# A change to a kernel

A Trainium2 kernel in Tile. Each change is traced through the code before it is run; then its result is given, and at the end why.

## The inputs

From the reference program:

~~~python
D_MODEL = 2048
BATCH = 1
SEQ = 256
DEPTH = 2
N_A = DEPTH // 2
N_B = DEPTH - N_A
MIX_W = D_MODEL
MEM_HEADS = 4
MEM_HEAD_DIM = 128
MEM_W = MEM_HEADS * MEM_HEAD_DIM
CHUNK = 128
G_HEADS = 12
G_DIM = 128
G_W = G_HEADS * G_DIM
MLA_HEADS = 12
NOPE_DIM = 128
ROPE_DIM = 64
V_DIM = 128
Q_RANK = 512
KV_RANK = 512
Q_BLOCK = 128
ROPE_THETA = 10000.0
D_FF = 5632
CONV_W = 3
EPS = 1e-6
kernel_name = "yoco_gmlp_mla_memxattn_convffn"
_drawn_inputs = setup_inputs
def setup_inputs(seed: int = 0) -> dict:
    key = jax.random.key(seed)
    ks = jax.random.split(key, 26)
    def nrm(k, shape, scale):
        return jax.random.normal(k, shape, jnp.float32) * scale
    def gain(k, shape):
        return 1.0 + 0.05 * jax.random.normal(k, shape, jnp.float32)
    D = D_MODEL
    return {
        "x": nrm(ks[0], (BATCH, SEQ, D), 1.0),
        "mem": nrm(ks[1], (BATCH, 256, D), 1.0),
        "positions": (jnp.arange(SEQ, dtype=jnp.int32)[None, :]
                      + jax.random.randint(ks[2], (BATCH, 1), 0, 1024, dtype=jnp.int32)),
        "g_mix": gain(ks[3], (DEPTH, D)),
        "g_ffn": gain(ks[4], (DEPTH, D)),
        "g_final": gain(ks[5], (D,)),
        "w_in_a": nrm(ks[6], (N_A, D, 2 * G_W + MEM_W), D ** -0.5),
        "g_v": gain(ks[7], (N_A, G_W)),
        "w_sp": nrm(ks[8], (N_A, G_HEADS, CHUNK, CHUNK), CHUNK ** -0.5),
        "b_sp": 1.0 + 0.1 * jax.random.normal(ks[9], (N_A, G_HEADS, CHUNK), jnp.float32),
        "g_kv": gain(ks[10], (D,)),
        "w_kv_a": nrm(ks[11], (D, KV_RANK + ROPE_DIM), D ** -0.5),
        "g_kv_lat": gain(ks[12], (KV_RANK,)),
        "w_in_b": nrm(ks[13], (N_B, D, Q_RANK + MEM_W), D ** -0.5),
        "g_q_lat": gain(ks[14], (N_B, Q_RANK)),
        "w_uq": nrm(ks[15], (N_B, Q_RANK, MLA_HEADS * (NOPE_DIM + ROPE_DIM)), Q_RANK ** -0.5),
        "w_uk": nrm(ks[16], (N_B, KV_RANK, MLA_HEADS, NOPE_DIM), KV_RANK ** -0.5),
        "w_uv": nrm(ks[17], (N_B, KV_RANK, MLA_HEADS, V_DIM), KV_RANK ** -0.5),
        "g_mem": gain(ks[18], (DEPTH, D)),
        "w_mem_kv": nrm(ks[19], (DEPTH, D, 2 * MEM_W), D ** -0.5),
        "w_out": nrm(ks[20], (DEPTH, MIX_W, D), MIX_W ** -0.5),
        "w_ffn_up": nrm(ks[21], (DEPTH, D, 2 * D_FF), D ** -0.5),
        "conv_w": nrm(ks[22], (DEPTH, CONV_W, 2 * D_FF), CONV_W ** -0.5),
        "conv_b": nrm(ks[23], (DEPTH, 2 * D_FF), 0.01),
        "w_ffn_down": nrm(ks[24], (DEPTH, D_FF, D), D_FF ** -0.5),
    }
def setup_inputs(seed=0):
    import zlib
    import numpy as np
    out = dict(_drawn_inputs(seed))
    spreads = {}
    factors = {'g_v': 3.061,
     'g_kv': 5.241,
     'g_kv_lat': 5.228,
     'g_q_lat': 8.0,
     'g_mem': 8.0,
     'conv_b': 6.249}
    for name, (base, spread) in spreads.items():
        noise = np.random.default_rng([zlib.crc32(name.encode()), seed]).standard_normal(out[name].shape)
        drawn = base * np.exp(spread * noise) if base else spread * noise
        out[name] = __import__('jax').numpy.asarray(drawn.astype(out[name].dtype))
    for name, factor in factors.items():
        out[name] = (out[name] * factor).astype(out[name].dtype)
    return out
~~~

## The kernel

This version passes the check below. Parts that the changes do not touch are left out, as marked.

~~~python
import math
from contextlib import ExitStack, nullcontext
import concourse.bass as bass
import concourse.tile as tile
from concourse import mybir
from concourse.masks import make_identity
F32 = mybir.dt.float32
F32R = mybir.dt.float32r
I32 = mybir.dt.int32
BF16 = mybir.dt.bfloat16
AF = mybir.ActivationFunctionType
ALU = mybir.AluOpType
AX = mybir.AxisListType
P = 128
D = 2048
S = 256
NB = D // P
GH = 12
GW = GH * 128
MH = 4
MW = 512
FF = 5632
FB = FF // P
QR = 512
KR = 512
ROPE = 64
HALF = ROPE // 2
THETA = 10000.0
EPS = 1e-6
FF_GROUPS = (4, 4, 3)
PLACE = 19
WARM = 10
def exact_pieces(value, bits, count):
    pieces, rest = [], value
    for _ in range(count):
        e = math.floor(math.log2(rest)) if rest > 0 else 0
        q = 2.0 ** (e - bits + 1)
        p = math.floor(rest / q) * q
        pieces.append(p)
        rest -= p
        if rest <= 0:
            break
    return pieces
def two_pi_pieces(scale, bits, count):
    from fractions import Fraction
    digits = Fraction(
# ... lines 47 to 61 left out
class Pending(list):
    def some(self):
        for f in self.pop(0) if self else ():
            f()
    def ask(self, steps, counts):
        for n in counts:
            self.append(steps[:n])
            steps = steps[n:]
        assert not steps
class Turn:
    def __init__(self, nc, p, small, n):
        self.nc, self.p, self.n = nc, p, n
        self.small = small.rearrange("p (b n c) -> p b n c", b=4, c=32)
    def squares(self, first, count):
        src = self.p[:, first * P : (first + count) * P].rearrange("p (n b c) -> p n b c", n=count, b=4)
        self.nc.vector.transpose(self.small[:, :, first : first + count, :].rearrange("p b n c -> p n b c"), src)
    def place(self, q, b):
        lanes = lambda i: slice(32 * i, 32 * i + 32)
        out = self.p[lanes(b)].rearrange("p (n q c) -> p n q c", n=self.n, q=4)[:, :, q, :]
        self.nc.sync.dma_start(out=out, in_=self.small[lanes(q), b])
    def places(self):
        return [lambda q=q, b=b: self.place(q, b) for q in range(4) for b in range(4)]
class Kernel:
    def __init__(self, ctx, tc, t, out):
        self.tc, self.nc, self.t, self.out = tc, tc.nc, t, out
        self.ctx = ctx
        self.n = 0
        self.pending = Pending()
        pool = lambda name, bufs=1, **k: ctx.enter_context(tc.tile_pool(name=name, bufs=bufs, **k))
        self.cp = pool("cp")
        self.wp = pool("wp")
        self.ap = pool("ap")
        self.ps = pool("ps", 8, space=bass.MemoryType.PSUM)
    def uid(self, s):
        self.n += 1
        return f"{s}_{self.n}"
    def psum(self, dt=F32):
        return self.ps.tile([P, 512], dt, tag="ps", name=self.uid("ps"))
    def tmp(self, pool, shape, tag, bufs=2, dt=F32):
        return pool.tile(shape, dt, tag=tag, name=self.uid(tag), bufs=bufs)
    def chunk(self, src, nk, ncol, gains=None, twice=False, place=PLACE):
        nc, n = self.nc, nk * ncol
        raw = self.wp.tile([P, 1024], F32, tag="raw", name=self.uid("raw"), bufs=4)
        hi = self.wp.tile([P, 1088], F32R, tag="whi", name=self.uid("whi"), bufs=4)
        lo = self.wp.tile([P, 1088], F32R, tag="wlo", name=self.uid("wlo"), bufs=4)
        hi, lo = (x[:, place : place + 1024] for x in (hi, lo))
# ... lines 108 to 126 left out
    def both_halves(self, src, gain):
        nc = self.nc
        raw = self.wp.tile([P, 1024], F32, tag="raw", name=self.uid("raw"), bufs=4)
        hi = self.wp.tile([P, 1088], F32R, tag="whi", name=self.uid("whi"), bufs=4)
        lo = self.wp.tile([P, 1088], F32R, tag="wlo", name=self.uid("wlo"), bufs=4)
        raw = raw.rearrange("p (o c) -> p o c", o=2)
        hi, lo = (x[:, : 2 * (512 + PLACE)].rearrange("p (o c) -> p o c", o=2)[:, :, :512] for x in (hi, lo))
        src = src.rearrange("p k (o c) -> p (k o) c", o=2)
        def load(o, engine=nc.sync):
            engine.dma_start(out=raw[:, o], in_=src[:, o])
        def parts(o):
            nc.scalar.activation(hi[:, o], raw[:, o], AF.Copy, scale=gain)
            nc.vector.scalar_tensor_tensor(lo[:, o], raw[:, o], gain, hi[:, o].bitcast(F32), ALU.mult, ALU.subtract)
        return load, parts, hi, lo
    def rows(self, w, c0, ncol):
        v = w.rearrange("(k p) c -> p k c", p=P)
        return lambda k, nk: v[:, k : k + nk, c0 : c0 + ncol]
    def mm_fm(self, jobs):
        mm = self.nc.tensor.matmul
        for acc, wh, wl, x, first, last in jobs:
            mm(acc, wh, x[:, :S], start=first, stop=False)
            mm(acc, wh, x[:, S:], start=False, stop=False)
        for acc, wh, wl, x, first, last in jobs:
            mm(acc, wl, x[:, :S], start=False, stop=last)
    def gemm_fm(self, src, kbs, nblk, rhs, evict, nk=2, gain=None, hooks={}):
        banks = [self.psum() for _ in range(nblk // 2)]
        accs = [bank[:, i * S : (i + 1) * S] for bank in banks for i in range(2)]
        chunks = list(range(0, len(kbs), nk))
        for c0 in range(0, len(chunks), 2):
            jobs = []
            for c in chunks[c0 : c0 + 2]:
                g = None if gain is None else [gain(kbs[c + i]) for i in range(nk)]
                hi, lo = self.chunk(src(kbs[c], nk), nk, nblk * P, g)
                for b in range(nblk):
                    cols = slice(b * P, (b + 1) * P)
                    for i in range(nk):
                        kk = c + i
                        first = kk == 0 and b % 2 == 0
                        jobs.append((accs[b], hi[:, i, cols], lo[:, i, cols], rhs(kbs[kk]), first, kk == len(kbs) - 1 and b % 2 == 1))
            self.mm_fm(jobs)
            for c in range(c0, min(c0 + 2, len(chunks))):
                for f in hooks.get(c, ()):
                    f()
        for b, bank in enumerate(banks):
            evict(2 * b, bank.rearrange("p (b s) -> p b s", b=2))
    def mm_tm(self, acc, x, tb, wh, wl, first, last):
        mm = self.nc.tensor.matmul
        xh, xl = x[:, tb * P : (tb + 1) * P], x[:, S + tb * P : S + (tb + 1) * P]
        mm(acc, xh, wh, start=first, stop=False)
        mm(acc, xh, wl, start=False, stop=False)
        mm(acc, xl, wh, start=False, stop=last)
    def gemm_tm(self, src, nkb, ncol, lhs, evict, nk=2, gain=None, hooks={}, late=0):
# ... lines 179 to 181 left out
        ET = mybir.EngineType
        def half(c, tb, hi, lo):
            for i in range(nk):
                k = c * nk + i
                self.mm_tm(accs[tb][:, :ncol], lhs(k), tb, hi[:, i, :], lo[:, i, :], k == 0, k == nkb - 1)
        def columns(c, hi, lo, h):
            s = slice(h * S, (h + 1) * S)
            for i in range(nk):
                k = c * nk + i
                self.mm_tm(accs[1 + h][:, :S], lhs(k), 1, hi[:, i, s], lo[:, i, s], k == 0, k == nkb - 1)
        kept = []
        with order(ET.PE):
# ... lines 194 to 206 left out
            with order(ET.DVE, ET.Activation):
# ... lines 208 to 213 left out
                else:
                    for tb in range(2):
                        evict(tb, accs[tb])
    def scaled(self, out, acc, r):
        self.nc.vector.tensor_tensor(out, acc, r.rearrange("p (o s) -> p o s", o=1).to_broadcast([P, 2, S]), ALU.mult)
    def split(self, hl, x):
        nc = self.nc
        nc.scalar.activation(hl[:, :S], x, AF.Copy)
        nc.vector.tensor_tensor(hl[:, S:], x, hl[:, :S].bitcast(F32), ALU.subtract)
    def split_pair(self, hl, x):
        nc = self.nc
        nc.scalar.activation(hl[:, :, :S], x, AF.Copy)
        nc.vector.tensor_tensor(hl[:, :, S:], x, hl[:, :, :S].bitcast(F32), ALU.subtract)
    def split_gain(self, hl, x, g):
        nc = self.nc
        nc.scalar.activation(hl[:, :S], x, AF.Copy, scale=g)
        nc.vector.scalar_tensor_tensor(hl[:, S:], x, g, hl[:, :S].bitcast(F32), ALU.mult, ALU.subtract)
    def rstd(self, out, sums, n, pool, tag):
        nc = self.nc
        shape = list(out.shape)
        v = self.tmp(pool, shape, tag + "v", 1)
        r = self.tmp(pool, shape, tag + "r", 1)
        q = self.tmp(pool, shape, tag + "q", 1)
        nc.vector.tensor_scalar(v, sums, 1.0 / n, EPS, ALU.mult, ALU.add)
        nc.scalar.activation(r, v, AF.Sqrt)
        nc.vector.reciprocal(r, r)
        nc.vector.tensor_tensor(q, r, r, ALU.mult)
        nc.vector.scalar_tensor_tensor(q, q, -0.5, v, ALU.mult, ALU.mult)
        nc.vector.scalar_tensor_tensor(out, q, 1.5, r, ALU.add, ALU.mult)
    def rstd_bc(self, out, ssum, n):
        acc = self.psum()
        self.nc.tensor.matmul(acc[:, :S], self.ones, ssum, start=True, stop=True)
        self.rstd(out, acc[:, :S], n, self.cp, "rb")
    def square_add(self, ssum, x, first, pool):
        nc = self.nc
        q = self.tmp(pool, [P, 2, S], "sq", 2)
        nc.gpsimd.tensor_tensor(q, x, x, ALU.mult)
        if first:
            nc.gpsimd.tensor_tensor(ssum, q[:, 0, :], q[:, 1, :], ALU.add)
        else:
            for i in range(2):
                nc.gpsimd.tensor_tensor(ssum, ssum, q[:, i, :], ALU.add)
    def constants(self):
        nc, cp = self.nc, self.cp
        self.ones = cp.tile([P, P], F32, name="ones")
        nc.vector.memset(self.ones, 1.0)
        self.gT = cp.tile([P, NG], F32, name="gT")
# ... lines 261 to 264 left out
        self.cT = cp.tile([P, 2, 4, FB * 2], F32, name="cT")
        warm = self.psum()
        for i in range(WARM):
            nc.tensor.matmul(warm[:, :P], self.ones, self.ones, start=True, stop=True)
    def masks(self):
        nc, cp = self.nc, self.cp
        self.ident = cp.tile([P, P], F32, name="ident")
        make_identity(nc, self.ident)
        self.keep = cp.tile([P, P], F32, name="keep")
# ... lines 274 to 278 left out
        self.fold = cp.tile([P, P], F32, name="fold")
        for h in range(2):
            nc.vector.tensor_tensor(self.fold[:, h * ROPE : (h + 1) * ROPE], i2[:, 0, :], i2[:, 1, :], ALU.add)
        self.mask = cp.tile([P, 3 * P], F32, name="mask")
# ... lines 283 to 288 left out
    def columns(self):
        self.nc.sync.dma_start(out=self.gT, in_=self.t["gains"])
    def gain(self, name, k):
        c = self.g[name] + k
        return self.gT[:, c : c + 1]
    def rope_angles(self, rt):
        nc, t = self.nc, self.t
        pi = rt.tile([P, 2], I32, name="pos_i")
        nc.sync.dma_start(out=pi, in_=t["positions"])
        pos = rt.tile([P, 2], F32, name="pos")
        nc.vector.tensor_copy(pos, pi)
        inv = rt.tile([P, HALF], F32, name="inv")
        for i, v in enumerate(INV_FREQ):
            nc.gpsimd.memset(inv[:, i : i + 1], v)
        ang = rt.tile([P, 2, HALF], F32, name="ang")
        for a in range(2):
            nc.vector.tensor_scalar(ang[:, a, :], inv, pos[:, a : a + 1], None, ALU.mult)
        k = rt.tile([P, 2, HALF], F32, name="turns")
        magic = 12582912.0
        for scale, pieces in ((4096.0, two_pi_pieces(4096, 7, 9)), (1.0, two_pi_pieces(1, 10, 5))):
            nc.vector.tensor_scalar(k, ang, 1.0 / (2 * math.pi * scale), magic, ALU.mult, ALU.add)
            nc.vector.tensor_scalar(k, k, magic, None, ALU.subtract)
            for p in pieces:
                nc.vector.scalar_tensor_tensor(ang, k, -p, ang, ALU.mult, ALU.add)
        nc.vector.tensor_scalar(ang, ang, 3.1415925, -3.1415925, ALU.min, ALU.max)
        cos = rt.tile([P, 2, P], F32, name="cos")
        sin = rt.tile([P, 2, P], F32, name="sin")
        sn = rt.tile([P, 2, HALF], F32, name="sn")
        nc.scalar.activation(sn, ang, AF.Sin)
        nc.scalar.activation(k, ang, AF.Sin, scale=0.5)
        nc.vector.tensor_tensor(k, k, k, ALU.mult)
        for tb in range(2):
# ... lines 321 to 327 left out
    def rope_tables(self):
        nc, cp = self.nc, self.cp
        self.cosT = cp.tile([P, S], F32, name="cosT")
        self.sinT = cp.tile([P, S], F32, name="sinT")
        acc = self.psum()
        for i, x in enumerate(self.rope):
            for a in range(2):
                nc.tensor.transpose(acc[:, i * S + a * P : i * S + (a + 1) * P], x[:, a, :], self.ident)
        nc.vector.tensor_copy(self.cosT, acc[:, :S])
        nc.vector.tensor_copy(self.sinT, acc[:, S:])
    def squares(self, total, x, h, pool):
        nc = self.nc
        x = x[:, 4 * h : 4 * h + 4, :]
        if h == 0:
            nc.scalar.activation(total, x, AF.Square)
            return
        sq = self.tmp(pool, [P, 4, S], "sq4", 2)
        nc.scalar.activation(sq, x, AF.Square)
        nc.vector.tensor_tensor(total, total, sq, ALU.add)
    def both_sums(self, total, pool):
        nc = self.nc
        ssum = self.tmp(pool, [P, S], "ssum0", 2)
        nc.vector.tensor_tensor(total[:, 0:2], total[:, 0:2], total[:, 2:4], ALU.add)
        nc.vector.tensor_tensor(ssum, total[:, 0, :], total[:, 1, :], ALU.add)
        acc = self.psum()
        for tb in range(2):
            nc.tensor.matmul(acc[:, S + tb : S + tb + 1], ssum[:, tb * P : (tb + 1) * P], self.ones[:, 0:1], start=True, stop=True)
        return acc
    def column_rstd(self, acc, rt, pool):
        self.rstd(rt, acc[:, S : S + 2], D, self.cp, "rt")
        diag = self.tmp(pool, [P, 2, P], "diag", 2)
        for tb in range(2):
            self.nc.vector.tensor_scalar(diag[:, tb, :], self.ident, rt[:, tb : tb + 1], None, ALU.mult)
        return diag
    def row_rstd(self, acc, rb, diag):
        self.nc.tensor.matmul(acc[:, :S], self.ones, diag.rearrange("p a c -> p (a c)"), start=True, stop=True)
        self.nc.vector.tensor_copy(rb, acc[:, :S])
    def start(self):
        nc, t, tc = self.nc, self.t, self.tc
        self.x = self.ap.tile([P, NB, S], F32, name="xT")
        self.xhl = self.ap.tile([P, NB, 512], F32R, tag="xhl", name=self.uid("xhl"))
        mhl = self.ap.tile([P, NB, 512], F32R, tag="big", name=self.uid("memhl"))
        self.kT = [pool.tile([P, MH, S], F32, name=self.uid("kT")) for pool in (self.mk, self.cp)]
        self.mv = [pool.tile([P, 2, MW], F32, name=self.uid("mv")) for pool in (self.mk, self.cp)]
        self.rt = self.cp.tile([P, 2], F32, name="rt0")
        self.rb = self.tmp(self.cp, [P, S], "rbc", 2)
        with tc.tile_pool(name="st", bufs=1) as st:
            self.gp = st
            mT = st.tile([P, NB, S], F32, name="memT")
            mrt = st.tile([P, 2], F32, name="mrt")
            mrb = st.tile([P, S], F32, name="mrb")
            mparts = st.tile([P, 4, S], F32, name="mparts")
            xparts = st.tile([P, 4, S], F32, name="xparts")
            def mem(k, n):
                nc.sync.dma_start(out=mT[:, k : k + n, :], in_=t["mem"][:, k : k + n, :])
            def load(h):
                k = slice(4 * h, 4 * h + 4)
                nc.sync.dma_start(out=self.x[:, k, :], in_=t["x"][:, k, :])
            def operand(h):
                for k in range(2 * h, 2 * h + 2):
                    self.split_gain(self.xhl[:, k, :], self.x[:, k, :], self.gain("g_mix", k))
            call = lambda f, *a: lambda: f(*a)
            sums = lambda x, parts, *hs: [call(self.squares, parts, x, h, st) for h in hs]
            kept = {}
            def ask(name, parts):
                kept[name] = self.both_sums(parts, st)
            def columns(name, rt):
                kept[name + "d"] = self.column_rstd(kept[name], rt, st)
            def rows(name, rb):
                self.row_rstd(kept[name], rb, kept[name + "d"])
            def ek(l, b, acc):
                self.scaled(self.kT[l][:, b : b + 2, :], acc, mrb)
            def ev(l, tb, acc):
                nc.scalar.activation(self.mv[l][:, tb, :], acc, AF.Copy, scale=mrt[:, tb : tb + 1])
            m = lambda k: mhl[:, k, :]
            w = t["w_mem_kv"]
            pair = lambda bank: bank.rearrange("p (b s) -> p b s", b=2)
            banks = [self.psum() for _ in range(4)]
            accs = [bank[:, i * S : (i + 1) * S] for bank in banks[:2] for i in range(2)]
            hooks = {
                3: sums(mT, mparts, 0), 7: sums(mT, mparts, 1), 8: [call(load, 0)], 10: [call(load, 1)],
                11: sums(mT, mparts, 2), 12: [call(load, 2)], 14: [call(load, 3)], 15: sums(mT, mparts, 3) + [call(ask, "m", mparts)],
            }
            pieces = {1: (1, 1), 2: (2, 2), 4: (4, 4), 8: (8, 4), 12: (12, 4)}
            mm = nc.tensor.matmul
            for k in range(NB):
                wload, parts, hi, lo = self.both_halves(self.rows(w[0], 0, 2 * MW)(k, 1), self.gain("g_mem", k))
                if k == 0:
                    wload(1, nc.scalar)
                    mem(0, 1)
                    self.columns()
                    wload(0)
                    self.split(mhl[:, 0, :], mT[:, 0, :])
                    parts(1)
                    parts(0)
                else:
                    if k in pieces:
# ... lines 425 to 430 left out
                    elif k % 2 == 0:
                        self.split_pair(mhl[:, k : k + 2, :], mT[:, k : k + 2, :])
                    for o in order:
                        parts(o)
                cols = lambda x, b: x[:, 1, b * P : (b + 1) * P]
                self.mm_fm([(accs[b], cols(hi, b), cols(lo, b), m(k), k == 0 and b % 2 == 0, k == NB - 1 and b % 2 == 1) for b in range(4)])
                for tb in range(2):
                    xh, xl = m(k)[:, tb * P : (tb + 1) * P], m(k)[:, S + tb * P : S + (tb + 1) * P]
                    mm(banks[2 + tb], xh, hi[:, 0], start=k == 0, stop=False)
                    mm(banks[2 + tb], xl, hi[:, 0], start=False, stop=False)
                for tb in range(2):
                    mm(banks[2 + tb], m(k)[:, tb * P : (tb + 1) * P], lo[:, 0], start=False, stop=k == NB - 1)
                for f in hooks.get(k, ()):
                    f()
            late = []
            hooks = (
                {
                    0: [self.masks, call(columns, "m", mrt)],
                    1: [call(rows, "m", mrb)],
                    2: [lambda: [ev(0, tb, banks[2 + tb]) for tb in range(2)], lambda: [ek(0, 2 * b, pair(banks[b])) for b in range(2)]],
                    **{3 + i: [call(operand, i)] for i in range(5)},
                },
                {
                    0: [lambda: [f() for f in late], call(operand, 5)], 1: [call(operand, 6)] + sums(self.x, xparts, 0), 2: [call(operand, 7)] + sums(self.x, xparts, 1),
                    3: sums(self.x, xparts, 2), 4: sums(self.x, xparts, 3), 5: [call(ask, "x", xparts)],
                    6: [lambda: nc.sync.dma_start(out=self.cT, in_=t["conv"]), call(columns, "x", self.rt)],
                    7: [call(rows, "x", self.rb)],
                },
            )
            g = lambda k: self.gain("g_mem", NB + k)
            self.gemm_fm(self.rows(w[1], MW, MW), list(range(NB)), MH, m, lambda b, acc: late.append(call(ek, 1, b, acc)), gain=g, hooks=hooks[0])
            self.gemm_tm(self.rows(w[1], 0, MW), NB, MW, m, lambda tb, acc: ev(1, tb, acc), gain=g, hooks=hooks[1])
    def memory_scores(self, l, h, q, pool, p):
        nc = self.nc
        acc = self.psum()
        for sb in range(2):
            nc.tensor.matmul(
                acc[:, sb * S : (sb + 1) * S], q[:, sb * P : (sb + 1) * P], self.kT[l][:, h, :], start=True, stop=True
            )
        scale = 128 ** -0.5
        mx = self.tmp(pool, [P, 2], "mx", 4)
        nc.vector.tensor_reduce(mx, acc.rearrange("p (a m) -> p a m", a=2), AX.X, ALU.max)
        nc.vector.tensor_scalar(mx, mx, -scale, None, ALU.mult)
        a4 = acc.rearrange("p (a m c) -> p a m c", a=2, m=2)
        den = self.tmp(pool, [P, 2], "den", 4)
        for sb in range(2):
            nc.scalar.activation(p[:, sb], a4[:, sb], AF.Exp, bias=mx[:, sb : sb + 1], scale=scale, accum_out=den[:, sb : sb + 1])
        nc.vector.reciprocal(den, den)
        for sb in range(2):
            nc.scalar.activation(p[:, sb], p[:, sb], AF.Copy, scale=den[:, sb : sb + 1])
    def memory_out(self, l, h, pT, hl):
        nc, v = self.nc, self.mv[l]
        o = self.psum()
        for mb in range(2):
            nc.tensor.matmul(o[:, :S], v[:, mb, h * P : (h + 1) * P], pT[:, mb * S : (mb + 1) * S], start=mb == 0, stop=mb == 1)
        self.split(hl[:, GH + h, :], o[:, :S])
    def add_residual(self, j, acc):
        x = self.x[:, j : j + 2, :]
        self.nc.vector.tensor_tensor(x, acc, x, ALU.add)
    def new_hl(self):
        self.xhl = self.ap.tile([P, NB, 512], F32R, tag="xhl", name=self.uid("xhl"))
        self.ssum = self.tmp(self.cp, [P, S], "ssum", 2)
    def next_operand(self, j, gain):
        x = self.x[:, j : j + 2, :]
        if gain is None:
            self.split_pair(self.xhl[:, j : j + 2, :], x)
        else:
            for i in range(2):
                self.split_gain(self.xhl[:, j + i, :], x[:, i, :], gain(j + i))
        self.square_add(self.ssum, x, j == 0, self.cp)
    def w_out(self, l, hl, order, hooks={}):
        self.new_hl()
        def group(g):
            def evict(b, acc):
                self.add_residual(4 * g + b, acc)
                self.next_operand(4 * g + b, lambda j: self.gain("g_ffn", l * NB + j))
            self.gemm_fm(self.rows(self.t["w_out"][l], g * 512, 512), order, 4, lambda k: hl[:, k, :], evict, hooks=hooks if g == 0 else {})
        for g in range(4):
            group(g)
    def ffn(self, l, after=None, to_tokens=None, tokens=None):
        nc, t = self.nc, self.t
        rb = self.tmp(self.cp, [P, S], "rbc", 2)
        xhl, ssum = self.xhl, self.ssum
        first = {3: [lambda: self.rstd_bc(rb, ssum, D)]}
        up, down = t["w_ffn_up"][l], t["w_ffn_down"][l]
        with self.tc.tile_pool(name=self.uid("ff"), bufs=1) as fp:
            g0 = 0
            for part, ng in enumerate(FF_GROUPS):
                h = self.ap.tile([P, NB, 512], F32R, tag="big", name=self.uid("h"))
                def conv(b, acc):
                    a = self.tmp(fp, [P, 2, S], "a", 2)
                    self.scaled(a, acc, rb)
                    c = self.tmp(fp, [P, 2, S], "c", 3)
                    for i in range(2):
                        w = lambda j: self.cT[:, l, j, b + i : b + i + 1]
                        nc.scalar.activation(c[:, i, :], a[:, i, :], AF.Identity, scale=w(2), bias=w(3))
                        for j in (1, 0):
                            o = c[:, i, 2 - j :]
                            nc.vector.scalar_tensor_tensor(o, a[:, i, : S - 2 + j], w(j), o, ALU.mult, ALU.add)
                    return c
                for g in range(g0, g0 + ng):
                    gate = self.tmp(fp, [P, 4, S], "gate", 2)
                    def eg(b, acc):
                        c = conv(4 * g + b, acc)
                        nc.scalar.activation(gate[:, b : b + 2, :], c, AF.Silu)
                    def ev(b, acc):
                        c = conv(FB + 4 * g + b, acc)
                        hv = self.tmp(fp, [P, 2, S], "hv", 2)
                        nc.vector.tensor_tensor(hv, gate[:, b : b + 2, :], c, ALU.mult)
                        j = 4 * (g - g0) + b
                        self.split_pair(h[:, j : j + 2, :], hv)
                    ks = list(range(NB))
                    extra = [to_tokens.get((g, i), {}) if to_tokens is not None else {} for i in range(2)]
# ... lines 544 to 556 left out
                    def ed(b, acc):
                        self.add_residual(4 * j + b, acc)
                        if last:
                            after(4 * j + b)
                    self.gemm_fm(src, list(range(4 * ng)), 4, lambda k: h[:, k, :], ed)
                g0 += ng
    def layer_a(self):
        nc, t, tc = self.nc, self.t, self.tc
        w, xhl, rt, rb = t["w_in_a"][0], self.xhl, self.rt, self.rb
        x = lambda k: xhl[:, k, :]
        ks = list(range(NB))
        with ExitStack() as ctx:
            la = ctx.enter_context(tc.tile_pool(name="la", bufs=1))
            vn = la.tile([P, 2, GW], F32, name="vn")
            vs = la.tile([P, 2, 3], F32, name="vs")
            zhooks = ({2: [lambda: self.rope_angles(la)]}, {4: [self.rope_tables]}, {})
            for c in range(3):
                def evz(tb, acc):
                    cols = slice(c * 512, (c + 1) * 512)
                    nc.scalar.activation(vn[:, tb, cols], acc, AF.Gelu, scale=rt[:, tb : tb + 1])
                    nc.scalar.activation(acc, vn[:, tb, cols], AF.Square, accum_out=vs[:, tb, c : c + 1])
                self.gemm_tm(self.rows(w, GW + c * 512, 512), NB, 512, x, evz, hooks=zhooks[c])
            vt = la.tile([P, 2], F32, name="vt")
            vr = la.tile([P, 2], F32, name="vr")
            nc.vector.tensor_reduce(vt, vs, AX.X, ALU.add)
            self.rstd(vr, vt, GW, self.cp, "rt")
            for tb in range(2):
                nc.vector.tensor_scalar(vn[:, tb, :], vn[:, tb, :], vr[:, tb : tb + 1], None, ALU.mult)
            qm = la.tile([P, MH, S], F32, name="qm")
            wT = la.tile([P, GH, P], F32, name="wT")
            bb = la.tile([P, GH, P], F32, name="bb")
            def spatial_weights():
                nc.sync.dma_start(out=bb, in_=t["b_sp"][0].rearrange("(o g) t -> o g t", o=1).to_broadcast([P, GH, P]))
                nc.sync.dma_start(out=wT, in_=t["w_sp"])
                for g in range(0, GH, 4):
                    mask = self.keep.rearrange("p (o t) -> p o t", o=1).to_broadcast([P, 4, P])
                    nc.vector.tensor_tensor(wT[:, g : g + 4, :], wT[:, g : g + 4, :], mask, ALU.mult)
            def gates(g0):
                for g in range(g0, g0 + 3):
                    acc = self.psum()
                    cols = slice(g * P, (g + 1) * P)
                    for n in range(2):
                        nc.tensor.matmul(acc[:, n * P : (n + 1) * P], vn[:, n, cols], wT[:, g, :], start=True, stop=True)
                    for n in range(2):
                        nc.vector.scalar_tensor_tensor(
                            vn[:, n, cols], acc[:, n * P : (n + 1) * P], self.gain("g_v", g), bb[:, g, :], ALU.mult, ALU.add
                        )
            def eq(b, acc):
                self.scaled(qm[:, b : b + 2, :], acc, rb)
            hooks = {1: [spatial_weights], **{4 + i: [lambda i=i: gates(3 * i)] for i in range(4)}}
            self.gemm_fm(self.rows(w, 2 * GW, MW), ks, MH, x, eq, hooks=hooks)
            hl = self.ap.tile([P, NB, 512], F32R, tag="big", name=self.uid("mainhl"))
            pm, small = (la.tile([P, MH * 512], F32, name=name) for name in ("pm", "small"))
            turned = Turn(nc, pm, small, 4 * MH)
            def scores(h):
                view = pm[:, 512 * h : 512 * (h + 1)].rearrange("p (m a c) -> p a m c", m=2, a=2)
                self.memory_scores(0, h, qm[:, h, :], la, view)
            def out(h):
                self.memory_out(0, h, pm[:, 512 * h : 512 * (h + 1)], hl)
            each = lambda f, *hs: [lambda h=h: f(h) for h in hs]
            mhooks = {2: each(scores, 0, 1), 4: each(scores, 2, 3) + [lambda: turned.squares(0, 8)]}, {0: [lambda: turned.squares(8, 8)]}, {5: each(out, *range(MH))}
            for c in range(3):
                def eu(b, acc):
                    g = 4 * c + b
                    u = self.tmp(la, [P, 2, S], "u", 2)
                    self.scaled(u, acc, rb)
                    nc.scalar.activation(u, u, AF.Gelu)
                    u4 = u.rearrange("p g (n t) -> p g n t", n=2)
                    v4 = vn[:, :, g * P : (g + 2) * P].rearrange("p n (g t) -> p g n t", g=2)
                    nc.vector.tensor_tensor(u4, u4, v4, ALU.mult)
                    self.split_pair(hl[:, g : g + 2, :], u)
                if c == 1:
                    self.pending.ask(turned.places(), [0] * 6 + [2] * 8)
                with tc.manual_schedule(engines={mybir.EngineType.SP}) if c else nullcontext():
                    self.gemm_fm(self.rows(w, c * 512, 512), ks, 4, x, eu, hooks=mhooks[c])
            self.w_out(0, hl, [12, 13, 14, 15] + list(range(12)))
    def layer_b(self):
        nc, t, tc = self.nc, self.t, self.tc
        xhl, ssum = self.xhl, self.ssum
        rb = self.tmp(self.cp, [P, S], "rbc", 2)
        w, wkv = t["w_in_b"][0], t["w_kv_a"]
        gm = lambda k: self.gain("g_mix", NB + k)
        gk = lambda k: self.gain("g_kv", k)
        ks = list(range(NB))
        x = lambda k: xhl[:, k, :]
        mm, tt = nc.tensor.matmul, nc.vector.tensor_tensor
        with tc.tile_pool(name="lb", bufs=1) as lb:
            ctx = ExitStack()
            qhl = lb.tile([P, 4, 512], F32R, name="qhl")
            chl = lb.tile([P, 4, 512], F32R, name="chl")
            krs = lb.tile([P, 2, S], F32R, name="krs")
            qm = lb.tile([P, MH, S], F32, name="qm1")
            lt = ctx.enter_context(tc.tile_pool(name="lt", bufs=1))
            def latent(name):
                lat = lt.tile([P, 4, S], F32, name=name)
                sums = lt.tile([P, S], F32, name=name + "s")
                def evict(b, acc):
                    self.scaled(lat[:, b : b + 2, :], acc, rb)
                    self.square_add(sums, lat[:, b : b + 2, :], b == 0, self.cp)
                def finish(dst, n, gain):
                    r = self.tmp(lt, [P, S], "lr", 2)
                    self.rstd_bc(r, sums, n)
                    for b in range(4):
                        tt(lat[:, b, :], lat[:, b, :], r, ALU.mult)
                        self.split_gain(dst[:, b, :], lat[:, b, :], self.gain(gain, b))
                return evict, finish
            def rotate(a):
                other = self.tmp(lb, [P, S], "rs", 2)
                nc.vector.stream_shuffle(other, a, [i ^ 16 for i in range(32)])
                r = self.tmp(lb, [P, S], "rm", 2)
                tt(r, a, self.cosT, ALU.mult)
                tt(other, other, self.sinT, ALU.mult)
                tt(r, r, other, ALU.add)
                return r
            ek, fk = latent("ck")
            self.gemm_fm(self.rows(wkv, 0, KR), ks, 4, x, ek, gain=gk, hooks={3: [lambda: self.rstd_bc(rb, ssum, D)]})
            eq, fq = latent("ql")
            self.gemm_fm(self.rows(w, 0, QR), ks, 4, x, eq, gain=gm, hooks={4: [lambda: fk(chl, KR, "g_kv_lat")]})
            kr = lt.tile([P, S], F32, name="kr")
            acc = self.psum()[:, :S]
            for c in range(0, NB, 8):
                both = self.chunk(self.rows(wkv, KR, ROPE)(c, 8), 8, ROPE, [gk(c + i) for i in range(8)], twice=True)
                for i in range(8):
                    for o in range(2):
                        mm(acc, both[:, i, :], x(c + i)[:, o * S : (o + 1) * S], start=c + i + o == 0, stop=c + i + o == NB)
            def rotary_key():
                nc.scalar.activation(kr, acc, AF.Copy)
                sums = self.psum()
                mm(sums[:, :S], self.fold, kr, start=True, stop=True)
                tt(kr, sums[:, :S], rb, ALU.mult)
                r = rotate(kr)
                nc.scalar.activation(krs[:, 0, :], r, AF.Copy)
                tt(krs[:, 1, :], r, krs[:, 0, :].bitcast(F32), ALU.subtract)
            def em(b, acc):
                self.scaled(qm[:, b : b + 2, :], acc, rb)
            hooks = {2: [rotary_key], 5: [lambda: fq(qhl, QR, "g_q_lat")]}
            self.gemm_fm(self.rows(w, QR, MW), ks, MH, x, em, gain=gm, hooks=hooks)
            hl = self.ap.tile([P, NB, 512], F32R, tag="big", name=self.uid("mainhl"))
            scratch = self.ap.tile([P, NB * 512], F32, tag="xhl", name="scratch")
            v = scratch[:, : 2 * GW].rearrange("p (a c) -> p a c", a=2)
            wuv = t["w_uv"][0].rearrange("r h v -> r (h v)")
            def values(c):
                def ev(tb, acc):
                    nc.scalar.activation(v[:, tb, c * 512 : (c + 1) * 512], acc, AF.Copy)
                self.gemm_tm(self.rows(wuv, c * 512, 512), 4, 512, lambda k: chl[:, k, :], ev)
            values(0)
            ctx.close()
            lp = ctx.enter_context(tc.tile_pool(name="lp", bufs=1))
            wuq = t["w_uq"][0]
            wuk = t["w_uk"][0].rearrange("r h n -> r (h n)")
            HD = 128 + ROPE
            scale = HD ** -0.5
            qn, qr, kn, pa = {}, {}, {}, {}
            def queries(pr):
# ... lines 711 to 713 left out
                for c in range(0, 4, 2):
                    hi, lo = self.chunk(src(c, 2), 2, 2 * HD)
                    jobs = []
                    for j, a in enumerate(accs):
                        cols = slice(j * P, (j + 1) * P)
                        jobs += [(a, hi[:, i, cols], lo[:, i, cols], qhl[:, c + i, :], c + i == 0 and j != 1, c + i == 3 and j != 0) for i in range(2)]
                    self.mm_fm(jobs)
                qn[pr] = self.tmp(lp, [P, 2, S], "qn", 2)
                nc.scalar.activation(qn[pr], banks[0].rearrange("p (j s) -> p j s", j=2), AF.Copy)
                r = rotate(accs[2])
                qr[pr] = self.tmp(lp, [P, 2, S], "qr", 2, F32R)
                for j in range(2):
                    own, far = (slice(o * ROPE, (o + 1) * ROPE) for o in (j, 1 - j))
                    nc.scalar.activation(qr[pr][own, j, :], r[own, :], AF.Copy)
                    tt(qr[pr][far, j, :], r[own, :], qr[pr][own, j, :].bitcast(F32), ALU.subtract)
            def keys(pr):
                kn[pr] = self.tmp(lp, [P, 2, S], "kn", 2)
                def ev(b, acc):
                    nc.scalar.activation(kn[pr][:, b : b + 2, :], acc, AF.Copy)
                self.gemm_fm(self.rows(wuk, pr * 256, 256), list(range(4)), 2, lambda k: chl[:, k, :], ev, nk=4)
            def scores(h):
                pr, j = divmod(h, 2)
                sc = self.psum()
                part = (slice(0, P), slice(P, 3 * P))
                for qb in range(2):
                    n = P * (qb + 1)
                    o = sc[:, part[qb]]
                    q = slice(qb * P, (qb + 1) * P)
                    mm(o, qn[pr][:, j, q], kn[pr][:, j, :n], start=True, stop=False)
                    for i in range(2):
                        mm(o, qr[pr][:, j, q], krs[:, i, :n], start=False, stop=i == 1)
                mx = self.tmp(lp, [P, 2], "mx", 4)
                den = self.tmp(lp, [P, 2], "den", 4)
                p = self.tmp(lp, [P, 3 * P], "p", 3)
                for qb in range(2):
                    nc.vector.tensor_tensor_reduce(
                        p[:, part[qb]], sc[:, part[qb]], self.mask[:, part[qb]], 1.0, -3e38, ALU.add, ALU.max, mx[:, qb : qb + 1]
                    )
                nc.vector.tensor_scalar(mx, mx, -scale, None, ALU.mult)
                for qb in range(2):
                    nc.scalar.activation(
                        p[:, part[qb]], p[:, part[qb]], AF.Exp, bias=mx[:, qb : qb + 1], scale=scale, accum_out=den[:, qb : qb + 1]
                    )
                nc.vector.reciprocal(den, den)
                for qb in range(2):
                    nc.vector.tensor_scalar(p[:, part[qb]], p[:, part[qb]], den[:, qb : qb + 1], None, ALU.mult)
                pa[h] = p
            def turn(h):
                p = pa.pop(h)
                acc = self.psum()
                for i in range(3):
                    nc.tensor.transpose(acc[:, i * P : (i + 1) * P], p[:, i * P : (i + 1) * P], self.ident)
                pT = self.tmp(lp, [P, 512], "pT", 3)
                nc.scalar.activation(pT[:, : 3 * P], acc[:, : 3 * P], AF.Copy)
                pa[h] = pT
            def attend(h):
                pT = pa.pop(h)
                o = self.psum()
                cols = slice(h * P, (h + 1) * P)
                mm(o[:, :S], v[:, 0, cols], pT[:, :S], start=True, stop=False)
                mm(o[:, P:S], v[:, 1, cols], pT[:, S : S + P], start=False, stop=True)
                self.split(hl[:, h, :], o[:, :S])
            pm = scratch[:, 2 * GW : 2 * GW + MH * 512]
            memory = Turn(nc, pm, lp.tile([P, MH * 512], F32, name="small"), 4 * MH)
            def mscores(h):
                self.memory_scores(1, h, qm[:, h, :], lp, pm[:, 512 * h : 512 * (h + 1)].rearrange("p (m a c) -> p a m c", m=2, a=2))
            def mout(h):
                self.memory_out(1, h, pm[:, 512 * h : 512 * (h + 1)], hl)
# ... lines 782 to 804 left out
    def run(self):
        nc, tc, t = self.nc, self.tc, self.t
        self.constants()
        with tc.tile_pool(name="mk", bufs=1) as self.mk:
            ET = mybir.EngineType
# ... lines 810 to 814 left out
        with tc.tile_pool(name="fin", bufs=1) as fin:
            xt = fin.tile([P, 2, D], F32, name="xt")
            sums = fin.tile([P, 2, 5], F32, name="fsums")
            r = fin.tile([P, 2], F32, name="froot")
            half = fin.tile([P, 1], F32, name="fexp")
# ... lines 820 to 823 left out
            def gains():
                gb.append(slot()[:, :D])
                nc.sync.dma_start(out=gb[0], in_=t["g_final"].rearrange("(o d) -> o d", o=1).to_broadcast([P, D]))
            def turn(j, a):
                src = self.x[:, j : j + 8, a * P : (a + 1) * P].rearrange("p j (b c) -> p j b c", b=4)
                dst = small[:, :, a, j : j + 8, :].rearrange("p b j c -> p j b c")
                tc.keep_in_program_order(nc.vector.transpose(dst, src))
            def place(q, b):
                lanes = lambda i: slice(32 * i, 32 * i + 32)
                out = xt[lanes(b)].rearrange("p a d -> p (a d)").rearrange("p (j q c) -> p j q c", j=2 * NB, q=4)[:, :, q, :]
                tc.keep_in_program_order(nc.sync.dma_start(out=out, in_=small[lanes(q), b].rearrange("p a j c -> p (a j) c")))
            one = lambda x, tb: x[:, tb : tb + 1]
            def add(tb, c, acc, n, last, scaled=True):
                o = xt[:, tb, c]
                nc.vector.tensor_tensor(o, acc, o, ALU.add)
                if not last:
                    return
                junk = self.tmp(fin, [P, 512], "fjunk", 2)[:, : c.stop - c.start]
                nc.vector.tensor_tensor_reduce(
                    junk, o, o, 1.0 / D, EPS if n == 0 else sums[:, tb, n - 1 : n], ALU.mult, ALU.add, sums[:, tb, n : n + 1]
                )
                if scaled:
                    nc.vector.tensor_tensor(o, o, gb[0][:, c], ALU.mult)
            def root(tb, n):
                nc.gpsimd.tensor_tensor(one(r, tb), sums[:, tb, n : n + 1], half, ALU.pow)
            def both(tb, c):
                y = xt[:, tb, c]
                nc.vector.scalar_tensor_tensor(y, y, one(r, tb), gb[0][:, c], ALU.mult, ALU.mult)
            def scale(tb, c):
                y = xt[:, tb, c]
                nc.vector.tensor_scalar(y, y, one(r, tb), None, ALU.mult)
            def scale_act(tb, c):
                y = xt[:, tb, c]
                nc.scalar.activation(y, y, AF.Copy, scale=one(r, tb))
            def store(engine, tb, c):
                engine.dma_start(out=self.out[0, tb * P : (tb + 1) * P, c], in_=xt[:, tb, c])
# ... lines 860 to 891 left out
INV_FREQ = [float(1.0 / (THETA ** (2.0 * i / ROPE))) for i in range(HALF)]
GAINS = (("g_mem", 32), ("g_mix", 32), ("g_ffn", 32), ("g_kv", 16), ("g_v", 12), ("g_kv_lat", 4), ("g_q_lat", 4))
NG = sum(n for _, n in GAINS)
_INS = ["g_final", "w_in_a", "b_sp", "w_kv_a", "w_in_b", "w_uq", "w_uk", "w_uv", "w_mem_kv", "w_out", "w_ffn_up", "w_ffn_down"]
# ... lines 896 to 911 left out
    parts = [pairs[:, :, :, :128].reshape(QR, GH // 2, 256), pairs[:, :, :, 128:][:, :, :, rope].reshape(QR, GH // 2, 2 * ROPE)]
    out["w_uq"] = np.concatenate(parts, axis=2).reshape(1, QR, -1)
    return {name: np.ascontiguousarray(v) for name, v in out.items()}
def kernel(**inputs):
# ... lines 916 to 919 left out
    for name, a in laid_out(inputs).items():
        arrays[f"in_{name}"] = a
        t[name] = nc.dram_tensor(f"in_{name}", a.shape, mybir.dt.from_np(a.dtype), kind="ExternalInput").ap()
    out = nc.dram_tensor("out_y", (1, S, D), F32, kind="ExternalOutput").ap()
# ... lines 924 to 928 left out
~~~

## The check

Each version is built for the chip and then run in the instruction-level simulator with its race detector on. The run must end, and the outputs must be finite and agree with the reference within bounds. A version can fail by a data race, a semaphore race, a deadlock, NaN or inf, wrong values, a read of memory that it has not written, or a refusal by the build. The simulator fills memory that was never written with NaN and refuses most reads of bytes that still belong to an earlier tile. Tile gives a tile its slot at its first write; tiles of one tag take their slots in the order in which the code first writes them, while other ready work may be reordered; a deadlock over slots is found when the kernel is built.

## Change 1, to the kernel above

~~~diff
--- before.py
+++ after.py
@@ -367,8 +367,8 @@
         self.x = self.ap.tile([P, NB, S], F32, name="xT")
         self.xhl = self.ap.tile([P, NB, 512], F32R, tag="xhl", name=self.uid("xhl"))
         mhl = self.ap.tile([P, NB, 512], F32R, tag="big", name=self.uid("memhl"))
-        self.kT = [pool.tile([P, MH, S], F32, name=self.uid("kT")) for pool in (self.mk, self.cp)]
-        self.mv = [pool.tile([P, 2, MW], F32, name=self.uid("mv")) for pool in (self.mk, self.cp)]
+        self.kT = [self.mk.tile([P, MH, 2 * S], F32R, name="kT0"), self.cp.tile([P, MH, S], F32, name="kT1")]
+        self.mv = [self.mk.tile([P, 2, 2, MW], F32R, name="mv0"), self.cp.tile([P, 2, MW], F32, name="mv1")]
         self.rt = self.cp.tile([P, 2], F32, name="rt0")
         self.rb = self.tmp(self.cp, [P, S], "rbc", 2)
         with tc.tile_pool(name="st", bufs=1) as st:
@@ -396,9 +396,20 @@
             def rows(name, rb):
                 self.row_rstd(kept[name], rb, kept[name + "d"])
             def ek(l, b, acc):
-                self.scaled(self.kT[l][:, b : b + 2, :], acc, mrb)
+                if l == 1:
+                    self.scaled(self.kT[1][:, b : b + 2, :], acc, mrb)
+                    return
+                k = self.tmp(st, [P, 2, S], "k0", 1)
+                self.scaled(k, acc, mrb)
+                self.split_pair(self.kT[0][:, b : b + 2, :], k)
             def ev(l, tb, acc):
-                nc.scalar.activation(self.mv[l][:, tb, :], acc, AF.Copy, scale=mrt[:, tb : tb + 1])
+                r = mrt[:, tb : tb + 1]
+                if l == 1:
+                    nc.scalar.activation(self.mv[1][:, tb, :], acc, AF.Copy, scale=r)
+                    return
+                hi, lo = self.mv[0][:, tb, 0, :], self.mv[0][:, tb, 1, :]
+                nc.scalar.activation(hi, acc, AF.Copy, scale=r)
+                nc.vector.scalar_tensor_tensor(lo, acc, r, hi.bitcast(F32), ALU.mult, ALU.subtract)
             m = lambda k: mhl[:, k, :]
             w = t["w_mem_kv"]
             pair = lambda bank: bank.rearrange("p (b s) -> p b s", b=2)
@@ -463,10 +474,16 @@
     def memory_scores(self, l, h, q, pool, p):
         nc = self.nc
         acc = self.psum()
+        mm, k = nc.tensor.matmul, self.kT[l][:, h, :]
         for sb in range(2):
-            nc.tensor.matmul(
-                acc[:, sb * S : (sb + 1) * S], q[:, sb * P : (sb + 1) * P], self.kT[l][:, h, :], start=True, stop=True
-            )
+            o, cols = acc[:, sb * S : (sb + 1) * S], slice(sb * P, (sb + 1) * P)
+            if l == 1:
+                mm(o, q[:, cols], k, start=True, stop=True)
+                continue
+            qh, ql = q[:, cols], q[:, S + sb * P : S + (sb + 1) * P]
+            mm(o, qh, k[:, :S], start=True, stop=False)
+            mm(o, qh, k[:, S:], start=False, stop=False)
+            mm(o, ql, k[:, :S], start=False, stop=True)
         scale = 128 ** -0.5
         mx = self.tmp(pool, [P, 2], "mx", 4)
         nc.vector.tensor_reduce(mx, acc.rearrange("p (a m) -> p a m", a=2), AX.X, ALU.max)
@@ -480,9 +497,17 @@
             nc.scalar.activation(p[:, sb], p[:, sb], AF.Copy, scale=den[:, sb : sb + 1])
     def memory_out(self, l, h, pT, hl):
         nc, v = self.nc, self.mv[l]
+        mm, cols = nc.tensor.matmul, slice(h * P, (h + 1) * P)
         o = self.psum()
         for mb in range(2):
-            nc.tensor.matmul(o[:, :S], v[:, mb, h * P : (h + 1) * P], pT[:, mb * S : (mb + 1) * S], start=mb == 0, stop=mb == 1)
+            m = slice(mb * S, (mb + 1) * S)
+            if l == 1:
+                mm(o[:, :S], v[:, mb, cols], pT[:, m], start=mb == 0, stop=mb == 1)
+                continue
+            hi, lo = (x[:, m] for x in pT)
+            mm(o[:, :S], v[:, mb, 0, cols], hi, start=mb == 0, stop=False)
+            mm(o[:, :S], v[:, mb, 0, cols], lo, start=False, stop=False)
+            mm(o[:, :S], v[:, mb, 1, cols], hi, start=False, stop=mb == 1)
         self.split(hl[:, GH + h, :], o[:, :S])
     def add_residual(self, j, acc):
         x = self.x[:, j : j + 2, :]
@@ -582,9 +607,8 @@
             self.rstd(vr, vt, GW, self.cp, "rt")
             for tb in range(2):
                 nc.vector.tensor_scalar(vn[:, tb, :], vn[:, tb, :], vr[:, tb : tb + 1], None, ALU.mult)
-            qm = la.tile([P, MH, S], F32, name="qm")
-            wT = la.tile([P, GH, P], F32, name="wT")
-            bb = la.tile([P, GH, P], F32, name="bb")
+            qm = self.tmp(la, [P, MH * 512], "qm", 1, F32R).rearrange("p (h c) -> p h c", h=MH)
+            wT, bb = (self.tmp(la, [P, MH * 512], tag, 1)[:, :GW].rearrange("p (g t) -> p g t", g=GH) for tag in ("turned", "square"))
             def spatial_weights():
                 nc.sync.dma_start(out=bb, in_=t["b_sp"][0].rearrange("(o g) t -> o g t", o=1).to_broadcast([P, GH, P]))
                 nc.sync.dma_start(out=wT, in_=t["w_sp"])
@@ -602,19 +626,29 @@
                             vn[:, n, cols], acc[:, n * P : (n + 1) * P], self.gain("g_v", g), bb[:, g, :], ALU.mult, ALU.add
                         )
             def eq(b, acc):
-                self.scaled(qm[:, b : b + 2, :], acc, rb)
+                q = self.tmp(la, [P, 2, S], "u", 2)
+                self.scaled(q, acc, rb)
+                self.split_pair(qm[:, b : b + 2, :], q)
             hooks = {1: [spatial_weights], **{4 + i: [lambda i=i: gates(3 * i)] for i in range(4)}}
             self.gemm_fm(self.rows(w, 2 * GW, MW), ks, MH, x, eq, hooks=hooks)
             hl = self.ap.tile([P, NB, 512], F32R, tag="big", name=self.uid("mainhl"))
-            pm, small = (la.tile([P, MH * 512], F32, name=name) for name in ("pm", "small"))
+            pm, small = (self.tmp(la, [P, MH * 512], tag, 1) for tag in ("turned", "square"))
             turned = Turn(nc, pm, small, 4 * MH)
             def scores(h):
                 view = pm[:, 512 * h : 512 * (h + 1)].rearrange("p (m a c) -> p a m c", m=2, a=2)
                 self.memory_scores(0, h, qm[:, h, :], la, view)
+            kept = []
+            def parts():
+                ph, pl = (self.tmp(la, [P, MH * 512], tag, 1, F32R) for tag in ("square", "qm"))
+                for h in (0, 2):
+                    cols = slice(512 * h, 512 * (h + 2))
+                    nc.scalar.activation(ph[:, cols], pm[:, cols], AF.Copy)
+                    nc.vector.tensor_tensor(pl[:, cols], pm[:, cols], ph[:, cols].bitcast(F32), ALU.subtract)
+                kept.extend((ph, pl))
             def out(h):
-                self.memory_out(0, h, pm[:, 512 * h : 512 * (h + 1)], hl)
+                self.memory_out(0, h, [x[:, 512 * h : 512 * (h + 1)] for x in kept], hl)
             each = lambda f, *hs: [lambda h=h: f(h) for h in hs]
-            mhooks = {2: each(scores, 0, 1), 4: each(scores, 2, 3) + [lambda: turned.squares(0, 8)]}, {0: [lambda: turned.squares(8, 8)]}, {5: each(out, *range(MH))}
+            mhooks = {2: each(scores, 0, 1), 4: each(scores, 2, 3) + [lambda: turned.squares(0, 8)]}, {0: [lambda: turned.squares(8, 8)]}, {3: [parts], 7: each(out, *range(MH))}
             for c in range(3):
                 def eu(b, acc):
                     g = 4 * c + b
@@ -626,7 +660,7 @@
                     nc.vector.tensor_tensor(u4, u4, v4, ALU.mult)
                     self.split_pair(hl[:, g : g + 2, :], u)
                 if c == 1:
-                    self.pending.ask(turned.places(), [0] * 6 + [2] * 8)
+                    self.pending.ask(turned.places(), [0] * 4 + [2] * 8)
                 with tc.manual_schedule(engines={mybir.EngineType.SP}) if c else nullcontext():
                     self.gemm_fm(self.rows(w, c * 512, 512), ks, 4, x, eu, hooks=mhooks[c])
             self.w_out(0, hl, [12, 13, 14, 15] + list(range(12)))
~~~

### Trace

1. The diff, hunk by hunk.
- `start`: `kT0` becomes F32R [P,4,512], `mv0` F32R [P,2,2,512], both in `mk`; layer 1 tiles keep their shapes.
- `ek`/`ev`: for l=0 a new tmp "k0" in `st` with `split_pair`; a hi/lo split of the values read from PSUM.
- `memory_scores`: l=0 runs three F32R matmuls per `sb` into halves of one bank.
- `memory_out`: l=0 runs three matmuls per `mb`; `pT` is a pair.
- `layer_a`: `qm` gets tag "qm" (F32R); `wT`, `bb` get tags "turned", "square", all bufs=1.
- `eq` uses tag "u" and splits.
- `pm`, `small` reuse "turned", "square"; `parts` makes `ph` ("square") and `pl` ("qm").
- Hooks: `parts` at 3, `out` moves 5 to 7; pending counts go from `[0] * 6` to `[0] * 4`.

2. Writers of `kT0`, `mv0`. `ek(0, 2*b, pair(banks[b]))` for b=0,1 writes heads 0:2 and 2:4; `split_pair` writes `[:, :, :S]` and `[:, :, S:]`, all 512 columns. "k0" has one slot: the second `scaled` waits for the first split's readers, which come earlier on DVE and ACT. `ev(0, tb)` writes `hi` and `lo`, 512 columns each, for tb=0,1. The `scalar_tensor_tensor` has one PSUM tensor input (`acc`), an SBUF pointer scalar and an SBUF second input, which is legal. ACT and DVE both read `banks[2+tb]`; DVE needs `hi` from ACT, so the reads are ordered. Both tiles are complete before `layer_a`.

3. Accumulation in `memory_scores`. Is one group's start clearing another's bits? The Trainium skill, PSUM — Partial Sum Buffer, states that a first matmul clears the written-bits of the whole bank on its quadrants, not the data, and that matmuls complete in program order. sb=0: start, add, add, stop on columns 0:256. sb=1 then starts on 256:512 and clears the bits; sb=0 gets no further matmul and its data stays. Shapes: `qh`, `ql` [128,128] (columns 0:128 and 256:384 for sb=0, 128:256 and 384:512 for sb=1), `k[:, :S]` 256 columns. Both operands are F32R; the sum qh·kh+qh·kl+ql·kh matches `mm_tm`.

4. `memory_out`. One group on `o[:, :S]`: start at mb=0 first matmul, stop at mb=1 third. `hi`, `lo` are `x[:, m]` of the 512-column head slice, the same `m` as the old `pT[:, mb*S:(mb+1)*S]`. Stationary `v[:, mb, 0, cols]` is F32R [128,128]. Terms vh·ph+vh·pl+vl·ph are right. For l=1, `pT` is still one AP and the branch leaves before the unpacking.

5. Hook indices. `gemm_fm` has `chunks = range(0,16,2)`, 8 entries; c0=0,2,4,6 and hooks fire for c in 0..7. Hook 3 fires after pair c0=2, hook 7 after the last pair, before `evict`. So `kept` is filled before `out` reads it. PSUM in that call: 2 banks plus 4 from `out`, 6 of 8 slots; each `o` is freed by `split`.

6. Are all 16 places traced before `parts`? `ask` appends 4 empty lists, then 8 lists of two. The call to `pending.some()` is in the left-out part of `chunk`. The passing counts test the rate: 14 entries had to be popped before `out` at hook 5 of c=2, which follows pair c0=4; chunks by then are 8+6=14, equal to 6+8. With one pop per chunk, the new 12 entries end at chunk 3 of c=2 (8+4=12), and `chunk` for pair c0=2 is called before hook 3. First place: fifth chunk of c=1, after `squares(8, 8)` at hook 0 of c=1 (after two chunks). Both ends fit.

7. Tag "turned": `wT` then `pm`. `wT` is written by DMA at hook 1 of the `eq` gemm and last read in `gates(9)` at hook 7. `pm` is first written by the Exp in `scores(0)` in c=0, later in the code. Its release needs only the `gates` matmuls, which precede. `pm` is fully written: 4 heads × both `sb` views. The unused columns 1536:2048 of `wT` are never read.

8. Tag "square": `bb`, `small`, `ph`. `bb` last read in `gates(9)`; `small` first written by `squares(0, 8)` at hook 4 of c=0. `ph` first written by ACT in `parts`, needing `small` released: its last readers are the place DMAs, which that same ACT copy already needs through `pm`. No new wait direction arises. `small` is written for n=0:8 and 8:16 before any place reads it.

9. Tag "qm": `qm`, then `pl`. `qm` heads 0:2, 2:4 are written by `eq`; last read in `scores(3)` at hook 4 of c=0. `pl` is written in c=2. Released long before.

10. Deadlock under `manual_schedule(SP)` for c=1,2. SP order is the code order: weight loads interleaved with places. A place needs `squares` (DVE) done, as WAR on `pm` and RAW on `small`; those depend on c=0 scores and on nothing later on SP. Loads of chunk 4 onward in c=2 need raw slots (bufs=4) freed by splits of chunks 0..3, which precede `parts` in the code and need no `ph`. If ACT blocks on `parts`, it waits for place DMAs traced earlier on SP; those sit behind loads whose slots depend on earlier splits only. The chain runs backward in code order at every link.

11. Tag "u": `eq` takes two tiles (b=0,2) in two slots, same shape [P,2,S] and bufs as `eu`; each is released after `split_pair`. Tags mixing F32 and F32R tiles have the same 8 KiB size; each `ph`, `pl` byte is written under its own name before `out`: columns 0:1024 and 1024:2048, and the `bitcast(F32)` read follows the ACT write of the same columns.

12. Space per partition. `mk`: 4+4 KiB becomes 8+8, +8 KiB. `la`: old qm 4, wT 6, bb 6, pm 8, small 8 = 32; new three slots of 8 = 24, −8 KiB. Net zero during `layer_a`. During `start`: +8 and "k0" 2 KiB = +10. Printed total there: `ap` 16+32+32=80; `wp` 16+17+17=50; `st` memT 16, mrb 1, parts 8, sq4 8, ssum0 2, diag 2, k0 2 = 39; `mk` 16; `cp` about 8 (kT1, mv1) + 2.75 + 0.5 + 3 (masks) + 2 (rope) + 2 + 2 + 4 + 3 ≈ 28. Sum about 213 KiB if `cp` is counted whole, against about 208 usable.

13. That sum is checked against the passing code: there it is 10 less, about 203. In `layer_a` the passing `la` holds vn 12 + 32 + u 4 + rope about 3.3 = 51, giving 80+50+28+8+51 = 217, above 208 yet passing; so the limit or the whole-pool count in step 12 is too strict. The new `start` total, 213, lies under a peak that passes, and new `layer_a` stays 217. The extent of `mk` in `run` is left out: if `ffn(0)` lies within it, its pool is a 4, c 6, gate 8, hv 4 = 22 KiB, total about 196.

14. Weighing. No uninitialised read, bank clash or slot cycle follows from the printed lines; space peaks do not rise. The riskiest access is `parts` reading `pm` after the place DMAs and taking the slot of `small`; `[0] * 4 + [2] * 8` with hook `3: [parts]` closes it at 12 chunks. Remaining risk is a build refusal on space or F32R handling. The forecast is a pass.

Verdict before the run: it passes the check (chance of passing: 77 in 100).

### Result

The version passed the check.

## Why change 1 passed

A near version was refused by the build:

~~~text
ValueError: Not enough space for pool "la" with 71.28125 kb per partition, max_allocated=0 in MemoryType.SB. There was 45.9375 kb per partition left
  Pool allocated at kernel.py:594
  line 957, in kernel: with tile.TileContext(nc, schedule_with_timeline_sim=True) as tc, ExitStack() as ctx:
~~~

From that version to this one (the hunks that bear on the fault; one other is left out):

~~~diff
--- before.py
+++ after.py
@@ -608,7 +608,6 @@
             for tb in range(2):
                 nc.vector.tensor_scalar(vn[:, tb, :], vn[:, tb, :], vr[:, tb : tb + 1], None, ALU.mult)
-            qm = la.tile([P, MH, 2 * S], F32R, name="qm")
-            wT = la.tile([P, GH, P], F32, name="wT")
-            bb = la.tile([P, GH, P], F32, name="bb")
+            qm = self.tmp(la, [P, MH * 512], "qm", 1, F32R).rearrange("p (h c) -> p h c", h=MH)
+            wT, bb = (self.tmp(la, [P, MH * 512], tag, 1)[:, :GW].rearrange("p (g t) -> p g t", g=GH) for tag in ("turned", "square"))
             def spatial_weights():
                 nc.sync.dma_start(out=bb, in_=t["b_sp"][0].rearrange("(o g) t -> o g t", o=1).to_broadcast([P, GH, P]))
@@ -634,19 +633,21 @@
             self.gemm_fm(self.rows(w, 2 * GW, MW), ks, MH, x, eq, hooks=hooks)
             hl = self.ap.tile([P, NB, 512], F32R, tag="big", name=self.uid("mainhl"))
-            pm, small = (la.tile([P, MH * 512], F32, name=name) for name in ("pm", "small"))
+            pm, small = (self.tmp(la, [P, MH * 512], tag, 1) for tag in ("turned", "square"))
             turned = Turn(nc, pm, small, 4 * MH)
             def scores(h):
                 view = pm[:, 512 * h : 512 * (h + 1)].rearrange("p (m a c) -> p a m c", m=2, a=2)
                 self.memory_scores(0, h, qm[:, h, :], la, view)
-            ph, pl = (la.tile([P, MH * 512], F32R, name=name) for name in ("ph", "pl"))
-            def parts(h):
-                cols = slice(512 * h, 512 * (h + 2))
-                nc.scalar.activation(ph[:, cols], pm[:, cols], AF.Copy)
-                nc.vector.tensor_tensor(pl[:, cols], pm[:, cols], ph[:, cols].bitcast(F32), ALU.subtract)
+            kept = []
+            def parts():
+                ph, pl = (self.tmp(la, [P, MH * 512], tag, 1, F32R) for tag in ("square", "qm"))
+                for h in (0, 2):
+                    cols = slice(512 * h, 512 * (h + 2))
+                    nc.scalar.activation(ph[:, cols], pm[:, cols], AF.Copy)
+                    nc.vector.tensor_tensor(pl[:, cols], pm[:, cols], ph[:, cols].bitcast(F32), ALU.subtract)
+                kept.extend((ph, pl))
             def out(h):
-                cols = slice(512 * h, 512 * (h + 1))
-                self.memory_out(0, h, (ph[:, cols], pl[:, cols]), hl)
+                self.memory_out(0, h, [x[:, 512 * h : 512 * (h + 1)] for x in kept], hl)
             each = lambda f, *hs: [lambda h=h: f(h) for h in hs]
-            mhooks = {2: each(scores, 0, 1), 4: each(scores, 2, 3) + [lambda: turned.squares(0, 8)]}, {0: [lambda: turned.squares(8, 8)]}, {2: each(parts, 0, 2), 5: each(out, *range(MH))}
+            mhooks = {2: each(scores, 0, 1), 4: each(scores, 2, 3) + [lambda: turned.squares(0, 8)]}, {0: [lambda: turned.squares(8, 8)]}, {3: [parts], 7: each(out, *range(MH))}
             for c in range(3):
                 def eu(b, acc):
~~~

SBUF space in pool `la` was the tightest place. The rule comes from the build message: a pool must fit in what is left, here 45.9375 kb per partition. Tiles of one tag share their slots.

The near version gave seven buffers their own room: `qm` 8, `wT` 6, `bb` 6, and `pm`, `small`, `ph`, `pl` 8 each, 52 KiB. `vn` 12, "u" 4 and 3360 bytes of small tiles add 19.28125, which gives the refused 71.28125.

This version folds the seven into three 8 KiB slots: `for tag in ("turned", "square")` serves `wT, bb` and then `pm, small`, and `for tag in ("square", "qm")` serves `ph, pl`. That makes 24 + 19.28125 = 43.28125, with 2.65625 to spare. The 8 KiB saved against the earlier kernel pays for the larger `kT0` and `mv0`.

The sharing cannot lock, because each earlier tenant's last reader is traced before the next tenant's first write: `gates(9)` before `scores(0)` and `turned.squares(0, 8)`, `scores(3)` and the place DMAs before `parts`.

The printed pools outside `la` sum to about 174 KiB, so the message implies about 220 usable. The Trainium skill, SBUF — State Buffer, gives 224 active and about 208 once a 16 KiB descriptor scratch is reserved; 220 lies between the two, and the printed lines do not show what this build reserves. A chip run: not run.

The trace in hindsight. Steps 7 to 9 (slot handovers) and step 12's "Net zero during `layer_a`" decided it; the recount agrees, 32 to 24 in `la` against 8 to 16 in `mk`.

Step 12's "about 208 usable" is false for this build: 174 + 45.9375 gives about 220. Step 13 saw the conflict but closed by comparison with the passing peak; the real margin is 2.65625 KiB.

Step 6 guessed one `pending.some()` per `chunk` from left-out lines, and step 10 leaned on it; step 13 noted that the extent of `mk` is left out. The pass does not show those lines, but it shows that neither point led to a fault, and it settles step 14's doubts on space and F32R, for the build and simulator. Step 14 ranked `parts` riskiest; space was what refused the near version.

To carry over. When a change adds hi/lo F32R copies to a kernel whose SBUF is nearly full, add up each pool's slots per tag against the earlier peak. For every bufs=1 tag that is reused, confirm that the earlier tile's last reader is traced before the next tile's first write.
